# A change to a kernel

A Trainium2 kernel in raw Bass. Each change is traced through the code before it is run; then its result is given, and at the end why.

## The inputs

From the reference program:

~~~python
D_MODEL = 1024
BATCH = 1
SEQ = 256
DEPTH = 2
NORM_EPS = 1e-6
D_FF = 2816
FFN_RES_SCALE = 0.5
CONV_K = 4
SSD_HEADS = 16
SSD_HEAD_DIM = 64
SSD_WIDTH = SSD_HEADS * SSD_HEAD_DIM
SSD_GROUPS = 2
SSD_STATE = 128
SSD_CHUNK = 128
SSD_XBC = SSD_WIDTH + 2 * SSD_GROUPS * SSD_STATE
LRU_WIDTH = 1024
LRU_BLOCKS = 16
LRU_BLOCK_DIM = LRU_WIDTH // LRU_BLOCKS
LRU_C = 8.0
HYB_IN = SSD_WIDTH + SSD_XBC + SSD_HEADS + LRU_WIDTH + LRU_WIDTH
HYB_SPLITS = (SSD_WIDTH,
              SSD_WIDTH + SSD_XBC,
              SSD_WIDTH + SSD_XBC + SSD_HEADS,
              SSD_WIDTH + SSD_XBC + SSD_HEADS + LRU_WIDTH)
HYB_OUT = SSD_WIDTH + LRU_WIDTH
DIFF_HEADS = 8
DIFF_HEAD_DIM = 64
DIFF_WIDTH = DIFF_HEADS * 2 * DIFF_HEAD_DIM
Q_BLOCK = 128
ROPE_THETA = 500000.0
ROT_DIM = DIFF_HEAD_DIM // 4
N_EVEN = (DEPTH + 1) // 2
N_ODD = DEPTH // 2
kernel_name = "hybrid_ssd_rglru_diffattn_macaron"
~~~

The reference program's inputs, by name, type and shape:

~~~text
x: float32 [1, 256, 1024]
norm_ff1: float32 [2, 1024]
ffn1_gate: float32 [2, 1024, 2816]
ffn1_up: float32 [2, 1024, 2816]
ffn1_down: float32 [2, 2816, 1024]
norm_mix: float32 [2, 1024]
norm_ff2: float32 [2, 1024]
ffn2_gate: float32 [2, 1024, 2816]
ffn2_up: float32 [2, 1024, 2816]
ffn2_down: float32 [2, 2816, 1024]
hyb_w_in: float32 [1, 1024, 4624]
ssd_conv_w: float32 [1, 4, 1536]
ssd_conv_b: float32 [1, 1536]
ssd_dt_bias: float32 [1, 16]
ssd_a_log: float32 [1, 16]
ssd_d: float32 [1, 16]
ssd_norm: float32 [1, 1024]
lru_conv_w: float32 [1, 4, 1024]
lru_conv_b: float32 [1, 1024]
lru_w_ra: float32 [1, 16, 64, 64]
lru_b_ra: float32 [1, 1024]
lru_w_ix: float32 [1, 16, 64, 64]
lru_b_ix: float32 [1, 1024]
lru_lambda: float32 [1, 1024]
hyb_w_out: float32 [1, 2048, 1024]
dif_w_qkv: float32 [1, 1024, 3072]
dif_lq1: float32 [1, 64]
dif_lk1: float32 [1, 64]
dif_lq2: float32 [1, 64]
dif_lk2: float32 [1, 64]
dif_subln: float32 [1, 128]
dif_w_o: float32 [1, 1024, 1024]
final_norm: float32 [1024]
~~~

## The kernel

This version passes the check below. Parts that the changes do not touch are left out, as marked.

~~~python
import math
from contextlib import ExitStack
import numpy as np
import concourse.bass as bass
from concourse import mybir
P = 128
D, T, FF = 1024, 256, 2816
DT, FT = D // P, FF // P
TC = T // P
F32, F32R, BF16 = mybir.dt.float32, mybir.dt.float32r, mybir.dt.bfloat16
ALU, ACT, AX = mybir.AluOpType, mybir.ActivationFunctionType, mybir.AxisListType.X
EPS = 1e-6
# ... lines 13 to 17 left out
NX, NL = XBC // P, LW // P
HEADS, HD = 16, 64
AH = 8
COL_Z, COL_XBC, COL_DT = 0, 1024, 2560
COL_GATE, COL_XB = 2576, 3600
# ... lines 23 to 25 left out
PHASES = [("ffn", 0), ("hyb", 0), ("ffn", 1), ("ffn", 2), ("att", 0), ("ffn", 3)]
PAIRS = {"ffn": FT + DT, "hyb": 18 + DT, "att": 12 + DT // 2}
VEC, _at = {}, 0
for _name, _n in (("norm_ff1", 16), ("norm_mix", 16), ("norm_ff2", 16), ("final_norm", 8), ("ssd_conv_w", 4 * NX),
                  ("ssd_conv_b", NX), ("lru_conv_w", 4 * NL), ("lru_conv_b", NL), ("lru_b_ra", NL), ("lru_b_ix", NL),
                  ("lru_lambda", NL), ("ssd_norm", 8), ("ssd_d", 8), ("dif_subln", 1)):
    VEC[_name] = _at
# ... lines 33 to 39 stand in the diff
def norm_weight(phases, n):
    if n == len(phases):
        return VEC["final_norm"]
    kind, i = phases[n]
    if kind == "ffn":
        return VEC["norm_ff1" if i % 2 == 0 else "norm_ff2"] + DT * (i // 2)
    return VEC["norm_mix"] + DT * (0 if kind == "hyb" else 1)
def trunk(nc, a, out, phases=PHASES):
    ctx = ExitStack()
    with ctx:
        def sb(name, shape, dt=F32):
            return ctx.enter_context(nc.sbuf_tensor(name, shape, dt))
        def sem(name):
            return ctx.enter_context(nc.semaphore(name))
# ... lines 54 to 59 left out
        rb = sb("rb", [P, T])
# ... lines 61 to 66 left out
        arena = sb("arena", [P, 16272])
        small = sb("small", [P, 160])
        heads = sb("heads", [HEADS, 3])
        psum = ctx.enter_context(nc.psum_tensor("psum", [P, 8, 512], F32))
        banks = [psum[:, i, :] for i in range(8)]
        scores_ps = psum[:, 5:7, :]
        def cst(name):
            lo_, hi_ = CON[name]
            return con[:, lo_:hi_]
        ones = cst("ones")
# ... lines 77 to 84 left out
        s_blk = sem("s_blk")
# ... lines 86 to 97 left out
        s_rb = sem("s_rb")
# ... lines 99 to 109 left out
        for kind, _ in phases:
# ... lines 111 to 118 left out
        rb2 = rb[:].unsqueeze(1).to_broadcast([P, 2, T])
        def tile_of(buf, s, k):
            return buf[:, s, 0:k * P].rearrange("p (k m) -> p k m", k=k)
        def load(sp, b, s, src, k, ring_full=True):
            if ring_full and not (isinstance(b, int) and b < RING):
                sp.wait_ge(s_wlo, b - RING + 1)
            sp.dma_start(tile_of(raw, s, k), src).then_inc(s_raw[s], 16)
        def load_x(sp, i):
            tiles = slice(2 * i, 2 * i + 2)
            sp.dma_start(h[:, tiles, :], a["xT"].rearrange("(d p) t -> p d t", p=P)[:, tiles, :]).then_inc(s_x[i], 16)
        def split_hi(act, b, s, k, turn, ring_full=True):
            if ring_full and not (isinstance(b, int) and b < RING):
                act.wait_ge(s_blk, b - RING + 1)
            act.wait_ge(s_raw[s], turn * 16 + 16)
            act.activation(whi[:, s, 0:k * P], raw[:, s, 0:k * P], ACT.Copy).then_inc(s_whi, 1)
# ... lines 134 to 137 left out
        def multiply(pe, b, s, k, x, k0, acc, start=True, stop=True, need=None, part=None):
            hi, lo = tile_of(whi, s, k), tile_of(wlo, s, k)
# ... lines 140 to 147 left out
            for j in part or range(k):
                mm = pe.matmul(acc, lo[:, j, :], x[:, k0 + j, 0, :], start=False, stop=stop and j == k - 1)
            if j == k - 1:
                mm.then_inc(s_blk, 1)
        def multiply_wide(pe, b, s, k, x, k0, acc, start=True, stop=True, need=None):
            hi, lo = tile_of(whi, s, k), tile_of(wlo, s, k)
# ... lines 154 to 160 left out
            for j in range(k):
                mm = pe.matmul(acc[:, T:2 * T], lo[:, j, :], x[:, k0 + j, 0, :], start=False,
                               stop=stop and j == k - 1)
            mm.then_inc(s_blk, 1)
# ... lines 165 to 171 left out
        def both(pair):
            return banks[pair % 2][:, :].rearrange("p (g t) -> p g t", g=2)
# ... lines 174 to 176 left out
        def convert_lo(dve, pair, k, hi_of_second=False):
# ... lines 178 to 180 left out
            if hi_of_second:
                s = b % RING
                dve.wait_ge(s_blk, b - RING + 1)
# ... lines 184 to 186 left out
        def read_out(eng, pair):
            if pair < 0:
                return
            n = max(m for m in range(len(phases)) if first[m] <= pair)
            kind, j = phases[n][0], pair - first[n]
            inner = {"ffn": FT, "hyb": 18, "att": 12}[kind]
            if j >= inner:
# ... lines 194 to 201 stand in the diff
            else:
                eng.wait_ge(s_h, DT * (n - 1) + d + 1)
        def residual_hi(act, n, d):
            fresh(act, n, d)
            w = norm_weight(phases, n) + d
            if n == len(phases):
                act.activation(fin[:, d, :], h[:, d, :], ACT.Copy, scale=vec[:, w:w + 1]).then_inc(s_fw, 1)
                return
            act.activation(xn[:, d, 0, :], h[:, d, :], ACT.Copy, scale=vec[:, w:w + 1]).then_inc(s_xhi, 1)
# ... lines 211 to 219 left out
        xsq = arena[:, 4096:4096 + DT * T].rearrange("p (d t) -> p d t", d=DT)
        def input_squares(act, d):
            act.activation(xsq[:, d:d + 2, :], h[:, d:d + 2, :], ACT.Square).then_inc(s_xsq, 1)
        def input_sums(dve):
            dve.wait_ge(s_xsq, DT // 2)
            dve.tensor_tensor(xsq[:, 0:4, :], xsq[:, 0:4, :], xsq[:, 4:8, :], ALU.add).then_inc(s_xadd, 1)
            dve.wait_ge(s_xadd, 1)
            dve.tensor_tensor(xsq[:, 0:2, :], xsq[:, 0:2, :], xsq[:, 2:4, :], ALU.add).then_inc(s_xadd, 1)
            dve.wait_ge(s_xadd, 2)
            dve.tensor_tensor(sumsq[:], xsq[:, 0, :], xsq[:, 1, :], ALU.add).then_inc(s_xadd, 1)
        def squares_before(n):
            return n - 1
        def residual_square(pool, n, d):
# ... lines 233 to 242 left out
            pool.tensor_tensor(sumsq[:], sumsq[:], sq[:], ALU.add).then_inc(s_acc, 1)
# ... lines 244 to 246 left out
        def token_sums(pe, n):
# ... lines 248 to 256 left out
            mm = pe.matmul(sums_bank(n), ones, sumsq[:], start=True, stop=not end)
            if end:
                pe.wait_ge(s_sq, (DT - 1) * (squares_before(n) + 1))
                mm = pe.matmul(sums_bank(n), ones, sq[:], start=False, stop=True)
            mm.then_inc(s_stat, 1)
        def token_rms(act, n):
            act.wait_ge(s_stat, n + 1)
            if n:
                act.wait_ge(s_rb, n)
            act.activation(rms[:], sums_bank(n), ACT.Sqrt, scale=1.0 / D, bias=eps[:, 0:1]).then_inc(s_rms, 1)
        def token_scale(dve, n):
            dve.wait_ge(s_rms, n + 1)
            dve.reciprocal(rb[:], rms[:]).then_inc(s_rb, 1)
            dve.wait_ge(s_rb, n + 1)
        def add_residual(dve, n, d, acc, scale):
            dve.wait_ge(s_acc, DT * squares_before(n) + d + 1)
            dve.scalar_tensor_tensor(h[:, d, :], acc, scale, h[:, d, :], ALU.mult, ALU.add).then_inc(s_h, 1)
# ... lines 274 to 276 left out
        def ffn_sync(sp, n, i):
# ... lines 278 to 284 left out
            if n == 0:
                gate_up(0, False)
                sp.dma_start(con[:, 0:P], a["con"][:, 0:P]).then_inc(s_ones, 16)
                gate_up(1, True)
                sp.dma_start(con[:, P:NCON], a["con"][:, P:NCON]).then_inc(s_const, 16)
                sp.dma_start(heads[:], a["heads"]).then_inc(s_const, 16)
# ... lines 291 to 324 left out
        def ffn_scalar(act, n, i, before):
            p0, t0, hb = first[n], 2 * first[n] // RING, hidden_before(n)
            def corrections(p, g):
                act.wait_ge(s_blk, p * 2 + 2)
                act.activation(cor[:, g, :, :], wide_parts(g)[1], ACT.Copy).then_inc(s_cor, 1)
# ... lines 330 to 332 left out
            def hidden_hi(q, g, j):
                act.wait_ge(s_hu, q + 1)
                act.activation(hid[:, bass.ds(j, 1), 0, :].rearrange("p a t -> p (a t)"), hu[:, g, :],
                               ACT.Copy).then_inc(s_hhi, 1)
# ... lines 337 to 366 left out
        def ffn_vector(dve, n, i, before):
            p0, hb = first[n], hidden_before(n)
            def merge(p, q, g, early=False):
                dve.wait_ge(s_blk, p * 2 + 2)
# ... lines 371 to 373 left out
                dve.tensor_tensor(gu[:, g, :, :], wide_parts(g)[0], cor[:, g, :, :], ALU.add).then_inc(s_gu, 1)
            def normalize(q, g):
                dve.wait_ge(s_gu, q + 1)
                dve.tensor_tensor(gu[:, g, :, :], gu[:, g, :, :], rb2, ALU.mult).then_inc(s_gn, 1)
# ... lines 378 to 421 left out
        def down_out(dve, n, d):
            p = first[n] + FT + d
            dve.wait_ge(s_blk, 2 * p + 2)
# ... lines 425 to 427 left out
            dve.scalar_tensor_tensor(h[:, d, :], acc[:, T:2 * T], 0.5, h[:, d, :], ALU.mult, ALU.add).then_inc(s_hr, 1)
            dve.wait_ge(s_hr, hidden_before(n) // FT * DT + d + 1)
            dve.scalar_tensor_tensor(h[:, d, :], acc[:, 0:T], 0.5, h[:, d, :], ALU.mult, ALU.add).then_inc(s_h, 1)
# ... lines 431 to 434 left out
        s_pr = sem("s_pr")
# ... lines 436 to 502 left out
        ident, tri = cst("ident"), cst("tri")
# ... lines 504 to 510 left out
        CONV = [8, 9, 10, 11, 0, 1, 2, 3, 4, 5, 6, 7]
# ... lines 512 to 520 left out
        def hyb_weights(pool):
            pool.memset(arena[:, 7168:9216], 0.0).then_inc(s_zero, 1)
# ... lines 523 to 529 left out
        def hyb_sync(sp, n, i):
            b = 2 * first[n]
            w_in, w_out = a["hyb_w_in"][0], a["hyb_w_out"][0]
            cols = [COL_XBC + P * t for t in CONV] + [COL_XB + P * t for t in range(NL)]
# ... lines 534 to 541 left out
        def hyb_tensor(pe, n, i):
            p0 = first[n]
            def dt_product():
                pe.wait_ge(s_wdt, 1)
                for k in range(DT):
                    mm = pe.matmul(banks[3][0:HEADS, 0:T], wdt[:, k, :], h[:, k, :], start=k == 0, stop=k == DT - 1)
                mm.then_inc(s_dtp, 1)
            def rows_to_tokens():
                pe.wait_ge(s_cs, 1)
                for k, r in enumerate((DTR[:, 0:P], DTR[:, P:T], NCS[:, 0:P], NCS[:, P:T], ECS[:, 0:P])):
                    mm = pe.transpose(banks[3][:, 16 * k:16 * k + 16], r, ident[0:HEADS, 0:HEADS])
# ... lines 553 to 560 left out
            def x_to_tokens(g):
# ... lines 562 to 566 left out
                for c in range(TC):
                    for m in range(2):
                        mm = pe.transpose(banks[(4, 2)[g % 2]][:, (2 * c + m) * P:(2 * c + m + 1) * P],
# ... lines 570 to 598 left out
            def group_sums(g):
# ... lines 600 to 602 left out
                for c in range(TC):
                    for k in range(4):
                        mm = pe.matmul(banks[2 + g][:, T + c:T + c + 1],
                                       sz[:, 4 * g + k, c * P:(c + 1) * P], ones[:, 0:1], start=k == 0, stop=k == 3)
                mm.then_inc(s_ysum, 1)
            def group_scale(g):
# ... lines 609 to 611 left out
                for c in range(TC):
                    mm = pe.matmul(banks[2][:, c * P:(c + 1) * P], yrb[:, g, c:c + 1].to_broadcast([P, P]), ident,
                                   start=True, stop=True)
                mm.then_inc(s_ybc, 1)
            after = {s: [] for s in range(18)}
# ... lines 617 to 648 left out
        def hyb_scalar(act, n, i, before):
# ... lines 650 to 662 left out
            def softplus_exp():
# ... lines 664 to 667 left out
                act.activation(E_, E_, ACT.Exp, scale=-1.0).then_inc(s_spe, 1)
                act.activation(lt[1], lt[1], ACT.Exp, scale=-1.0).then_inc(s_spe, 1)
# ... lines 670 to 685 left out
            def decays_of_lru(k):
                act.wait_ge(s_gs, 8 * k + 8)
                for t in range(4 * k, 4 * k + 4):
                    act.activation(la[:, t % 4, :], lr[:, t % 4, :], ACT.Exp, scale=nlam8[:, t:t + 1]).then_inc(s_at, 1)
                act.wait_ge(s_at, 8 * k + 4)
                for t in range(4 * k, 4 * k + 4):
                    act.activation(lr[:, t % 4, :], lr[:, t % 4, :], ACT.Tanh, scale=lam8[:, t:t + 1]).then_inc(s_at, 1)
            def mult_of_lru(k):
                act.wait_ge(s_v, 3 * k + 2)
                act.activation(lr[:, :, :], lr[:, :, :], ACT.Sqrt, scale=SQRT_UP).then_inc(s_mu, 1)
            def silu_z(k):
                act.wait_ge(s_pr, 12 + 2 * k)
                v = sz[:, 4 * k:4 * k + 4, :]
                act.activation(v, v, ACT.Silu).then_inc(s_sz, 1)
            def gelu(k):
                act.wait_ge(s_pr, 15 + k)
                v = gate_of(k)
                act.activation(v, v, ACT.Gelu_apprx_tanh).then_inc(s_gl, 1)
            def lru_hi(k):
                act.wait_ge(s_yb, k + 1)
                for m in range(2):
                    act.activation(hid[:, 8 + 2 * k + m, 0, :], gate_of(k)[:, m, :], ACT.Copy).then_inc(s_bhi, 1)
# ... lines 708 to 711 left out
            def y_hi(t):
                act.wait_ge(s_yn, t + 1)
                act.activation(hid[:, t, 0, :], xbc[:, t, :], ACT.Copy).then_inc(s_yhi, 1)
# ... lines 715 to 753 left out
        def hyb_vector(dve, n, i, before):
            p0 = first[n]
            links = [0]
            def link(ins):
                ins.then_inc(s_sp, 1)
                links[0] += 1
                dve.wait_ge(s_sp, links[0])
            def scaled(j, dst):
                dve.wait_ge(s_blk, 2 * (p0 + j) + 2)
                dve.tensor_tensor(dst, both(p0 + j), rb2, ALU.mult).then_inc(s_pr, 1)
            def conv_taps(j):
                for k in (2, 1, 0):
                    for m in range(2):
# ... lines 767 to 773 left out
                        dve.scalar_tensor_tensor(o, pad[:, j % 2, m, k:k + T], column(name + "_w", k * step + c), o,
                                                 ALU.mult, ALU.add).then_inc(s_tap, 1)
# ... lines 776 to 781 left out
            def softplus_args():
                dve.wait_ge(s_dtp, 1)
                link(dve.tensor_tensor(X_, banks[3][0:HEADS, 0:T], rb[0:HEADS, :], ALU.mult))
                dve.tensor_scalar(X_, X_, heads[:, 0:1], None, ALU.add).then_inc(s_spx, 1)
                dve.tensor_scalar(lt[0], vec[:, VEC["lru_lambda"]:VEC["lru_lambda"] + NL], -1.0, None,
                                  ALU.mult).then_inc(s_spx, 1)
            def softplus_u():
                dve.wait_ge(s_spe, 5)
                dve.tensor_scalar(U_, E_, 1.0, None, ALU.add).then_inc(s_spu, 1)
                dve.tensor_scalar(lt[2], lt[1], 1.0, None, ALU.add).then_inc(s_spu, 1)
# ... lines 792 to 811 left out
            def sums_of_dt():
# ... lines 813 to 816 left out
                dve.tensor_scalar(ECS[:, 0:P], cs[:, 0:P], -1.0, cs[:, P - 1:P], ALU.mult, ALU.add).then_inc(s_cs, 1)
# ... lines 818 to 827 left out
            def take_x(g):
# ... lines 829 to 831 left out
                dst = xtok[:, :, 4 * g * HD:(4 * g + 4) * HD].rearrange("p c (q e) -> p c q e", q=4)
                dve.tensor_tensor(dst, src, dts.unsqueeze(3).to_broadcast([P, TC, 4, HD]), ALU.mult).then_inc(s_xt, 1)
# ... lines 834 to 844 left out
            def take_y(t):
                dve.wait_ge(s_y, 2 * t + 2)
                dve.scalar_tensor_tensor(xbc[:, t, :], xbc[:, t, :], column("ssd_d", t), banks[6][:, 0:T], ALU.mult,
                                         ALU.add).then_inc(s_yr, 1)
            def lru_mult2(k):
# ... lines 850 to 854 left out
                dve.scalar_tensor_tensor(lr[:, :, :], t, 1.0, lr[:, :, :], ALU.add, ALU.mult).then_inc(s_v, 1)
            def lru_scan(k):
# ... lines 857 to 860 left out
                for t in range(4 * k, 4 * k + 4):
                    dve.tensor_tensor_scan(lh[:, t, :], la[:, t % 4, :], li[:, t % 4, :], 0.0, ALU.mult,
                                           ALU.add).then_inc(s_hl, 1)
# ... lines 864 to 916 left out
            def read_pair(j):
                if j < 10:
                    scaled(j, pad[:, j % 2, :, 3:3 + T])
                elif j < 14:
                    scaled(j, sz[:, 2 * (j - 10):2 * (j - 10) + 2, :])
                else:
                    gate_scaled(j - 14)
# ... lines 924 to 941 left out
            def out_tile(d, between=lambda: None):
                p = p0 + 18 + d
                dve.wait_ge(s_blk, 2 * (p0 + 18) + OUT_BLOCKS.index((d, 1)) + 1)
# ... lines 945 to 976 left out
            lru_ix(1)
            gate_y(3)
        s_lamin = sem("s_lamin")
        s_lam = sem("s_lam")
# ... lines 981 to 989 stand in the diff
        s_mx = sem("s_mx")
        s_nm = sem("s_nm")
        s_exp = sem("s_exp")
        s_at1 = sem("s_at1")
        s_tr = sem("s_tr")
        s_ats = sem("s_ats")
        s_vtp = sem("s_vtp")
        s_vt = sem("s_vt")
# ... lines 998 to 1000 left out
        s_orb = sem("s_orb")
        s_on = sem("s_on")
        s_ot = sem("s_ot")
        s_ohi = sem("s_ohi")
        s_olo = sem("s_olo")
# ... lines 1006 to 1017 stand in the diff
        ats = places["ats"].rearrange("p (h k) -> p h k", h=AH)
        vf = places["vf"].rearrange("p (b k) -> p b k", b=2)
# ... lines 1020 to 1029 stand in the diff
        def out_acc(n, k):
# ... lines 1031 to 1044 stand in the diff
                load(sp, b, b % RING, wo[:, d * P:(d + 1) * P].rearrange("(k p) m -> p k m", p=P), DT)
                b += 1
        def att_tensor(pe, n, i):
            p0 = first[n]
# ... lines 1049 to 1060 stand in the diff
                    pe.wait_ge(s_mask, 4)
                else:
                    pe.wait_ge(s_exp, 4 * t)
                for c in range(2):
                    pe.matmul(banks[5 + c][:, 0:W3], maskb[:, 0:P], maskb[:, P:P + W3], start=True, stop=False)
                for rows, cols, at_, to in ((0, P, 0, P), (P, T, P, W3)):
                    for c in range(2):
                        q, k = (qr[64 * c:64 * c + 64, t % 2, g, :] for g in range(2))
                        mm = pe.matmul(banks[5 + c][:, at_:to], q[:, rows:rows + P], k[:, 0:cols], start=False,
# ... lines 1070 to 1092 stand in the diff
                pe.wait_ge(s_vt, i + 1)
# ... lines 1094 to 1103 stand in the diff
                    v0, v1 = (vt[:, c, t * P:t * P + P] for c in range(TC))
                    pe.matmul(o[:, 0:P], ats[:, t, 0:P], v0, start=True, stop=True)
                    pe.matmul(o[:, P:T], ats[:, t, P:T], v0, start=True, stop=False)
                    mm = pe.matmul(o[:, P:T], ats[:, t, T:W3], v1, start=False, stop=True)
                mm.then_inc(s_o, 1)
# ... lines 1109 to 1134 stand in the diff
                    b = 2 * (p0 + j) + m
                    multiply(pe, b, b % RING, DT, xn, 0, half(p0 + j, m),
                             need=(lambda t: pe.wait_ge(s_xlo, DT * n + t + 1)) if j + m == 0 else None)
                if j == 0:
                    token_sums(pe, n)
                for task in after[j]:
                    task()
            def out_block(k, part=None):
# ... lines 1143 to 1173 stand in the diff
                for qb, (lo, hi) in enumerate(QB):
                    for c in range(2):
                        k = 2 * qb + c
                        act.activation(pr[:, t % 2, c, lo:hi], banks[5 + c][:, lo:hi], ACT.Exp, scale=0.125,
                                       bias=nm[:, t % 2, k:k + 1], accum_out=sm[:, t % 2, k:k + 1]).then_inc(s_exp, 1)
# ... lines 1179 to 1188 stand in the diff
                    act.wait_ge(s_orb, i - 1)
                for k in range(4):
                    act.activation(squares[:, i % 2, k, :], banks[O_BANK[i]][:, k * P:(k + 1) * P], ACT.Square,
                                   accum_out=oss[:, i % 2, k:k + 1]).then_inc(s_osq, 1)
                act.wait_ge(s_osq, 4 * i + 4)
                act.activation(orms[:, i % 2, :], oss[:, i % 2, :], ACT.Sqrt, scale=1.0 / P,
                               bias=eps[:, 0:1]).then_inc(s_orms, 1)
            def output_hi(i):
                act.wait_ge(s_ot, i + 1)
# ... lines 1198 to 1225 stand in the diff
            for s in (14, 15):
                convert_hi(act, p0 + s, DT)
                for m in range(2):
                    residual_hi(act, n + 1, 2 * (s - 14) + m)
            return [lambda: [residual_hi(act, n + 1, d) for d in (4, 5)],
                    lambda: [residual_hi(act, n + 1, d) for d in (6, 7)]]
        def att_vector(dve, n, i, before):
            p0 = first[n]
            def lambda_products():
                dve.wait_ge(s_lamin, 16)
                dve.tensor_tensor(lprod, lamin[:, 0:2], lamin[:, 2:4], ALU.mult).then_inc(s_lam, 1)
                dve.tensor_copy(maskb[:, 0:P], ident).then_inc(s_mask, 1)
                for at_ in (P, P + T):
                    dve.tensor_copy(maskb[:, at_:at_ + P], cst("neg")).then_inc(s_mask, 1)
                dve.memset(maskb[:, 2 * P:3 * P], 0.0).then_inc(s_mask, 1)
            def lambda_value():
                dve.wait_ge(s_lame, 1)
                dve.tensor_tensor(lam, lexp[:, 0:1], lexp[:, 1:2], ALU.subtract).then_inc(s_lam, 1)
                dve.wait_ge(s_lam, 2)
                dve.tensor_scalar(lam, lam, LAMBDA_INIT, None, ALU.add).then_inc(s_lam, 1)
# ... lines 1246 to 1265 stand in the diff
            def maxima(t):
                dve.wait_ge(s_sc, t + 1)
                for qb, (lo, hi) in enumerate(QB):
                    dve.tensor_reduce(mx[:, t % 2, 2 * qb:2 * qb + 2], scores_ps[:, :, lo:hi], AX,
                                      ALU.max).then_inc(s_mx, 1)
# ... lines 1271 to 1277 stand in the diff
                    dve.wait_ge(s_at1, c[0])
# ... lines 1279 to 1295 stand in the diff
                dve.wait_ge(s_orb, i + 1)
                if i >= 2:
                    dve.wait_ge(s_ot, i - 1)
                dve.tensor_tensor(on[:, i % 2, :, :], banks[O_BANK[i]][:, :].rearrange("p (k e) -> p k e", k=4),
                                  orb[:, i % 2, :].unsqueeze(2).to_broadcast([P, 4, P]), ALU.mult).then_inc(s_on, 1)
            def output_lo(i):
                dve.wait_ge(s_ohi, i + 1)
                dve.scalar_tensor_tensor(hid[:, 2 * i:2 * i + 2, 1, :],
# ... lines 1304 to 1336 stand in the diff
            output_lo(3)
            def out_pair(e, between=lambda: None):
                p = p0 + 12 + e
                dve.wait_ge(s_blk, 2 * p + 2)
                for m in range(2):
                    add_residual(dve, n, 2 * e + m, out_acc(n, 2 * e + m), 1.0)
                between()
                for m in range(2):
                    residual_lo(dve, n + 1, 2 * e + m)
            for s in (14, 15):
# ... lines 1347 to 1358 stand in the diff
        def _(sp):
            load_x(sp, 0)
            sp.dma_start(vec[:], a["vec"]).then_inc(s_vec, 16)
            for i in range(1, DT // 2):
                load_x(sp, i)
            for n, (kind, i) in enumerate(phases):
                {"ffn": ffn_sync, "hyb": hyb_sync, "att": att_sync}[kind](sp, n, i)
            for d in range(0, DT, 2):
                sp.wait_ge(s_fin, d // 2 + 1)
                sp.dma_start(out.rearrange("(d p) t -> p d t", p=P)[:, d:d + 2, :], fin[:, d:d + 2, :]
                             ).then_inc(s_out, 16)
            sp.wait_ge(s_out, 16 * DT // 2)
        @block.tensor
        def _(pe):
            pe.wait_ge(s_warm, 1)
            for _ in range(WARM):
                pe.matmul(banks[7][:, 0:T], rb[:, 0:P], rb[:], start=True, stop=True)
            for n, (kind, i) in enumerate(phases):
                {"ffn": ffn_tensor, "hyb": hyb_tensor, "att": att_tensor}[kind](pe, n, i)
            token_sums(pe, last)
        @block.scalar
        def _(act):
            act.wait_ge(s_eps, 1)
            act.activation(small[:, 0:1], eps[:, 0:1], ACT.Sqrt).then_inc(s_table, 1)
            act.wait_ge(s_vec, 16)
            before = [lambda: residual_hi(act, 0, 0), lambda: None]
            for n, (kind, i) in enumerate(phases):
                before = {"ffn": ffn_scalar, "hyb": hyb_scalar, "att": att_scalar}[kind](act, n, i, before)
# ... lines 1387 to 1390 left out
        def _(dve):
            dve.memset(eps[:], EPS).then_inc(s_eps, 1)
            dve.memset(rb[:], 0.0).then_inc(s_warm, 1)
            dve.wait_ge(s_vec, 16)
            before = [lambda: residual_lo(dve, 0, 0), lambda: None]
            for n, (kind, i) in enumerate(phases):
                before = {"ffn": ffn_vector, "hyb": hyb_vector, "att": att_vector}[kind](dve, n, i, before)
# ... lines 1398 to 1400 left out
            for d in range(0, DT, 2):
                dve.wait_ge(s_fw, d + 2)
                dve.tensor_tensor(fin[:, d:d + 2, :], fin[:, d:d + 2, :], rb2, ALU.mult).then_inc(s_fin, 1)
        @block.gpsimd
        def _(pool):
            for n in range(len(phases) + 1):
                for d in range(DT) if n else ():
                    residual_square(pool, n, d)
                if n == 0:
                    pool.wait_ge(s_gu, 4)
                    if any(kind == "hyb" for kind, _ in phases):
                        hyb_weights(pool)
                    pool.dma_start(lamin, a["lam"]).then_inc(s_lamin, 16)
                if n < len(phases) and phases[n][0] != "ffn":
                    {"hyb": hyb_gpsimd, "att": att_gpsimd}[phases[n][0]](pool, n)
MATRICES = ["ffn1_gate", "ffn1_up", "ffn1_down", "ffn2_gate", "ffn2_up", "ffn2_down", "hyb_w_in", "hyb_w_out",
            "dif_w_qkv", "dif_w_o", "lru_w_ra", "lru_w_ix"]
def tables():
    con = np.zeros((P, NCON), np.float32)
    def put(name, v):
        con[:, CON[name][0]:CON[name][1]] = v
    put("ident", np.eye(P))
    put("ones", 1.0)
    put("tri", np.triu(np.ones((P, P))))
    put("neg", np.triu(np.full((P, P), MASKED), 1))
    hd, rot = 64, 16
    half = rot // 2
# ... lines 1428 to 1441 stand in the diff
def kernel(**inputs):
    import numpy as _np
    import concourse.bacc as _bacc
    from concourse import mybir as _mybir
# ... lines 1446 to 1450 left out
    rows += [_np.repeat(x["ssd_d"].reshape(-1), HD).reshape(-1, P), x["dif_subln"].reshape(-1, P)]
    arrays = {
# ... lines 1453 to 1455 left out
        "lam": _np.ascontiguousarray(_np.stack([x[k][0] for k in ("dif_lq1", "dif_lq2", "dif_lk1", "dif_lk2")], axis=1)),
# ... lines 1457 to 1461 left out
    args = {k: nc.dram_tensor(f"in_{k}", v.shape, _mybir.dt.from_np(v.dtype), kind="ExternalInput").ap()
            for k, v in arrays.items()}
    out = nc.dram_tensor("out_h", (D, T), _mybir.dt.float32, kind="ExternalOutput").ap()
# ... lines 1465 to 1467 left out
~~~

## The check

Each version is built for the chip and then run in the instruction-level simulator with its race detector on. The run must end, and the outputs must be finite and agree with the reference within bounds. A version can fail by a data race, a semaphore race, a deadlock, NaN or inf, wrong values, a read of memory that it has not written, or a refusal by the build. The simulator fills memory that was never written with NaN and refuses most reads of bytes that still belong to an earlier tile.

## Change 1, to the kernel above

~~~diff
--- before.py
+++ after.py
@@ -33,7 +33,7 @@
     _at += _n
 NVEC = _at
 CON, _at = {}, 0
-for _name, _n in (("ones", P), ("ident", P), ("tri", P), ("neg", P), ("rot", P), ("cos", T), ("sin", T)):
+for _name, _n in (("ones", P), ("ident", P), ("tri", P), ("neg", P), ("cos", T), ("sin", T)):
     CON[_name] = (_at, _at + _n)
     _at += _n
 NCON = _at
@@ -194,8 +194,12 @@
                 eng.wait_ge(s_h, DT * n + (j - inner + 1) * (2 if kind == "att" else 1))
             elif kind == "ffn":
                 eng.wait_ge(s_gu, hidden_before(n) + j + 1)
+            elif kind == "hyb":
+                eng.wait_ge(s_pr, j + 1)
+            elif j < AH:
+                eng.wait_ge(s_qraw, j + 1)
             else:
-                eng.wait_ge(s_pr if kind == "hyb" else s_qkv, j + 1)
+                eng.wait_ge(s_vraw, j - AH + 1)
         def fresh(eng, n, d):
             if n == 0:
                 eng.wait_ge(s_x[d // 2], 16)
@@ -981,9 +985,14 @@
         s_lamp = sem("s_lamp")
         s_lame = sem("s_lame")
         s_mask = sem("s_mask")
-        s_qkv = sem("s_qkv")
-        s_rot = sem("s_rot")
         s_t1 = sem("s_t1")
+        s_qraw = sem("s_qraw")
+        s_vraw = sem("s_vraw")
+        s_rbt = sem("s_rbt")
+        s_rtok = sem("s_rtok")
+        s_rope = sem("s_rope")
+        s_qt = [sem(f"s_qt{i}") for i in range(2)]
+        s_qz = sem("s_qz")
         s_t2 = sem("s_t2")
         s_qr = sem("s_qr")
         s_sc = sem("s_sc")
@@ -1006,12 +1015,15 @@
         W3 = 3 * P
         places, at = {}, 0
         for name, size in (("qk", 4 * T), ("t1", 2 * T), ("t2", 2 * T), ("qr", 4 * T), ("pr", 4 * W3), ("aa", 2 * W3),
-                           ("tmp", W3), ("ats", AH * W3), ("vf", 4 * T), ("vt", TC * D), ("on", 4 * T), ("squares", 4 * T)):
+                           ("tmp", W3), ("ats", AH * W3), ("vf", 4 * T), ("vt", TC * D), ("on", 4 * T), ("squares", 4 * T),
+                           ("qt", 4 * T), ("maskb", T), ("rope", 2 * T)):
             places[name] = arena[:, at:at + size]
             at += size
         qk = places["qk"].rearrange("p (b g t) -> p b g t", b=2, g=2)
         t1, t2 = (places[x].rearrange("p (g t) -> p g t", g=2) for x in ("t1", "t2"))
-        qr = places["qr"].rearrange("p (b g t) -> p b g t", b=2, g=2)
+        qr, qt = (places[x].rearrange("p (b g t) -> p b g t", b=2, g=2) for x in ("qr", "qt"))
+        rb_cos, rb_sin = (places["rope"][:, k * T:(k + 1) * T] for k in range(2))
+        rtok = small[:, 66:68]
         pr = places["pr"].rearrange("p (b c k) -> p b c k", b=2, c=2)
         aa = places["aa"].rearrange("p (b k) -> p b k", b=2)
         tmp = places["tmp"]
@@ -1020,10 +1032,9 @@
         vt = places["vt"].rearrange("p (c e) -> p c e", c=TC)
         on, squares = (places[x].rearrange("p (b k e) -> p b k e", b=2, k=4) for x in ("on", "squares"))
         oss, orms, orb = (small[:, 42 + 8 * k:50 + 8 * k].rearrange("p (b k) -> p b k", b=2) for k in range(3))
-        O_BANK, OT_BANK = (2, 2, 2, 5), (3, 3, 3, 6)
-        maskb = arena[:, 14976:15232].bitcast(BF16)
+        O_BANK, OT_BANK, VT_BANK = (2, 2, 6, 2), (3, 3, 3, 5), (4, 4, 4, 5)
+        maskb = places["maskb"].bitcast(BF16)
         mx, nm, sm, rc = (small[:, 8 * k:8 * k + 8].rearrange("p (b k) -> p b k", b=2) for k in range(4))
-        rl = small[:, 32:36].rearrange("p (b k) -> p b k", b=2)
         lam, wsub, lprod, lexp = small[:, 36:37], small[:, 37:38], small[0:64, 38:40], small[:, 40:42]
         lamin = small[0:64, 146:150]
         QB = [(0, P), (P, W3)]
@@ -1031,14 +1042,23 @@
             if k < 4:
                 return (half(first[n] + 12, 0), half(first[n] + 13, 0), banks[4][:, 0:T], banks[7][:, 0:T])[k]
             return half(first[n] + 12 + k // 2, k % 2)
-        def v_pair(i):
-            return i if i < 2 else AH + i
+        def turn(sp, t):
+            sp.wait_ge(s_qraw, t + 1)
+            if t < 2:
+                sp.wait_ge(s_qz, 1)
+            else:
+                sp.wait_ge(s_t2, t - 1)
+            for c in (0, HD):
+                for to, at_ in ((c, c + 8), (c + 8, c)):
+                    sp.dma_start(qt[to:to + 8, t % 2, :, :], qk[at_:at_ + 8, t % 2, :, :]).then_inc(s_qt[t % 2], 16)
         def att_sync(sp, n, i):
             b = 2 * first[n]
             w, wo = a["dif_w_qkv"][0], a["dif_w_o"][0]
             cols = [c for t in range(AH) for c in (P * t, D + P * t)]
-            cols = [2 * D + P * t for t in range(4)] + cols + [2 * D + P * t for t in range(4, AH)]
-            for c in cols:
+            cols += [2 * D + P * t for t in range(AH)]
+            for j, c in enumerate(cols):
+                if j % 2 == 0 and j >= 8:
+                    turn(sp, j // 2 - 4)
                 load(sp, b, b % RING, w[:, c:c + P].rearrange("(k p) m -> p k m", p=P), DT)
                 b += 1
             for d in range(DT):
@@ -1049,12 +1069,12 @@
             def lambda_sums():
                 pe.wait_ge(s_lam, 1)
                 pe.matmul(banks[3][:, 0:2], ones[0:64, :], lprod, start=True, stop=True).then_inc(s_lamp, 1)
-            def turn(t):
-                pe.wait_ge(s_qkv, t + 3)
-                if t:
-                    pe.wait_ge(s_t2, t)
-                pe.matmul(banks[4][:, :], cst("rot"), qk[:, t % 2, :, :].rearrange("p g t -> p (g t)"), start=True,
-                          stop=True).then_inc(s_rot, 1)
+            def scale_to_tokens():
+                pe.wait_ge(s_rb, n + 1)
+                for c in range(TC):
+                    mm = pe.matmul(banks[3][:, 2 + c:3 + c], rb[:, c * P:(c + 1) * P], ident[:, 0:1], start=True,
+                                   stop=True)
+                mm.then_inc(s_rbt, 1)
             def scores(t):
                 pe.wait_ge(s_qr, t + 1)
                 if t == 0:
@@ -1070,23 +1090,21 @@
                                        stop=to == W3)
                 mm.then_inc(s_sc, 1)
             def weights_turned(t):
-                pe.wait_ge(s_at1, 6 * t + 6)
+                pe.wait_ge(s_at1, 5 * t + 5)
                 if t:
                     pe.wait_ge(s_ats, t)
                 for k in range(3):
                     mm = pe.transpose(banks[7][:, k * P:k * P + P], aa[:, t % 2, k * P:k * P + P], ident)
                 mm.then_inc(s_tr, 1)
             def v_turned(i):
-                pe.wait_ge(s_qkv, v_pair(i) + 1)
-                if i == 0:
-                    pe.wait_ge(s_lame, 1)
-                elif i == 2:
-                    pe.wait_ge(s_t2, AH)
-                else:
+                pe.wait_ge(s_vraw, i + 1)
+                if i == 3:
+                    pe.wait_ge(s_exp, 4 * AH)
+                elif i:
                     pe.wait_ge(s_vt, i)
                 for c in range(TC):
                     for m in range(2):
-                        mm = pe.transpose(banks[3 + i // 2][:, (2 * c + m) * P:(2 * c + m + 1) * P],
+                        mm = pe.transpose(banks[VT_BANK[i]][:, (2 * c + m) * P:(2 * c + m + 1) * P],
                                           vf[:, i % 2, m * T + c * P:m * T + c * P + P], ident)
                 mm.then_inc(s_vtp, 1)
             def outputs(i):
@@ -1094,10 +1112,10 @@
                 pe.wait_ge(s_ats, 2 * i + 2)
                 if i == 0:
                     pe.wait_ge(s_rms, n + 1)
-                elif i < 3:
-                    pe.wait_ge(s_on, i)
+                elif i == 2:
+                    pe.wait_ge(s_exp, 4 * AH)
                 else:
-                    pe.wait_ge(s_exp, 4 * AH)
+                    pe.wait_ge(s_on, (i + 1) // 2)
                 for m in range(2):
                     t = 2 * i + m
                     o = banks[O_BANK[i]][:, m * T:(m + 1) * T]
@@ -1109,26 +1127,26 @@
             def outputs_turned(i):
                 pe.wait_ge(s_on, i + 1)
                 if i == 0:
-                    pe.wait_ge(s_vt, 2)
+                    pe.wait_ge(s_lame, 1)
+                    pe.wait_ge(s_rtok, 1)
                 elif i < 3:
                     pe.wait_ge(s_olo, i)
+                else:
+                    pe.wait_ge(s_vt, 4)
                 for k in range(4):
                     mm = pe.transpose(banks[OT_BANK[i]][:, k * P:(k + 1) * P], on[:, i % 2, k, :], ident)
                 mm.then_inc(s_ot, 1)
             after = {s: [] for s in range(12)}
-            after[0] += [lambda_sums]
+            after[1] += [lambda_sums, scale_to_tokens]
+            after[11] += [lambda: outputs_turned(0)]
             for t in range(AH):
-                if t < 6:
-                    after[t + 6] += [lambda t=t: weights_turned(t)]
+                after[t + 4] += [lambda t=t: weights_turned(t)]
             for t in range(AH):
-                after[t + 4] += [lambda t=t: scores(t)]
-            for t in range(AH):
-                after[t + 3] += [lambda t=t: turn(t)]
-            after[1] += [lambda: v_turned(0)]
-            after[2] += [lambda: v_turned(1)]
-            after[8] += [lambda: outputs(0)]
-            after[10] += [lambda: outputs(1), lambda: outputs_turned(0)]
-            after[11] += [lambda: v_turned(2), lambda: outputs_turned(1)]
+                after[t + 2] += [lambda t=t: scores(t)]
+            for i in range(3):
+                after[i + 9] += [lambda i=i: v_turned(i)]
+            after[10] += [lambda: outputs(0)]
+            after[11] += [lambda: outputs(1)]
             for j in range(12):
                 read_out(pe, p0 + j - 2)
                 for m in range(2):
@@ -1143,31 +1161,36 @@
                 b = 2 * (p0 + 12) + k
                 if part is None or part[0] == 0:
                     if k == 2:
-                        pe.wait_ge(s_vt, 4)
-                    elif k != 3:
+                        pe.wait_ge(s_vt, 3)
+                    elif k == 3:
+                        pe.wait_ge(s_ats, AH)
+                    else:
                         read_out(pe, p0 + (10, 11, 0, 0, 12, 12, 13, 13)[k])
                 multiply(pe, b, b % RING, DT, hid, 0, out_acc(n, k),
                          need=(lambda t: pe.wait_ge(s_olo, t // 2 + 1)) if k == 0 else None, part=part)
-            out_block(0, range(0, 4))
+            out_block(0, range(0, 2))
             v_turned(3)
-            out_block(1, range(0, 4))
-            weights_turned(6)
+            out_block(1, range(0, 2))
             outputs(2)
-            out_block(2, range(0, 4))
-            weights_turned(7)
+            out_block(2, range(0, 2))
+            outputs_turned(1)
+            out_block(3, range(0, 2))
             outputs(3)
             outputs_turned(2)
+            for k in range(4):
+                out_block(k, range(2, 4))
             outputs_turned(3)
-            for k in range(3):
+            for k in range(4):
                 out_block(k, range(4, 6))
-            for k in range(3):
+            for k in range(4):
                 out_block(k, range(6, 8))
-            for k in range(3, DT):
+            for k in range(4, DT):
                 out_block(k)
         def att_scalar(act, n, i, before):
             p0 = first[n]
             def lambda_exp():
                 act.wait_ge(s_lamp, 1)
+                act.wait_ge(s_rbt, 1)
                 act.activation(lexp, banks[3][:, 0:2], ACT.Exp).then_inc(s_lame, 1)
             def exponentials(t):
                 act.wait_ge(s_nm, t + 1)
@@ -1179,10 +1202,28 @@
             def take_weights(t):
                 act.wait_ge(s_tr, t + 1)
                 act.activation(ats[:, t, :], banks[7][:, 0:W3], ACT.Copy).then_inc(s_ats, 1)
+            def take_scale():
+                act.wait_ge(s_rbt, 1)
+                act.activation(rtok, banks[3][:, 2:2 + TC], ACT.Copy).then_inc(s_rtok, 1)
+            def take_qk(t):
+                act.wait_ge(s_blk, 2 * (p0 + t) + 2)
+                if t >= 2:
+                    act.wait_ge(s_qt[t % 2], 64 * (t // 2))
+                    act.wait_ge(s_t1, t - 1)
+                act.activation(qk[:, t % 2, :, :], both(p0 + t), ACT.Copy).then_inc(s_qraw, 1)
             def take_v(i):
+                act.wait_ge(s_blk, 2 * (p0 + AH + i) + 2)
+                if i >= 2:
+                    act.wait_ge(s_vtp, i - 1)
+                act.activation(vf[:, i % 2, :].rearrange("p (g t) -> p g t", g=2), both(p0 + AH + i),
+                               ACT.Copy).then_inc(s_vraw, 1)
+            def scale_v(i):
                 act.wait_ge(s_vtp, i + 1)
-                act.activation(vt[:, :, i * T:(i + 1) * T], banks[3 + i // 2][:, :].rearrange("p (c e) -> p c e", c=TC),
-                               ACT.Copy).then_inc(s_vt, 1)
+                act.wait_ge(s_rtok, 1)
+                for c in range(TC):
+                    ins = act.activation(vt[:, c, i * T:(i + 1) * T], banks[VT_BANK[i]][:, c * T:(c + 1) * T], ACT.Copy,
+                                         scale=rtok[:, c:c + 1])
+                ins.then_inc(s_vt, 1)
             def output_rms(i):
                 act.wait_ge(s_o, i + 1)
                 if i >= 2:
@@ -1198,28 +1239,33 @@
                 act.activation(hid[:, 2 * i:2 * i + 2, 0, :], banks[OT_BANK[i]][:, :].rearrange("p (m t) -> p m t", m=2),
                                ACT.Copy, scale=wsub).then_inc(s_ohi, 1)
             todo = {s: [] for s in range(14)}
-            todo[2] += [lambda_exp]
-            todo[3] += [lambda: take_v(0)]
-            todo[4] += [lambda: take_v(1)]
-            todo[13] += [lambda: output_hi(1), lambda: take_v(2)]
-            for t in range(6):
-                todo[t + 8] += [lambda t=t: take_weights(t)]
+            todo[2] += [lambda_exp, take_scale]
             for t in range(AH):
-                todo[t + 6] += [lambda t=t: exponentials(t)]
-            todo[10] += [lambda: output_rms(0)]
-            todo[12] += [lambda: output_hi(0), lambda: output_rms(1)]
+                todo[t + 2] += [lambda t=t: take_qk(t)]
+            for t in range(AH):
+                todo[t + 4] += [lambda t=t: exponentials(t)]
+            for t in range(AH):
+                todo[t + 6] += [lambda t=t: take_weights(t)]
+            for i in range(3):
+                todo[i + 10] += [lambda i=i: take_v(i)]
+            for i in range(3):
+                todo[i + 11] += [lambda i=i: scale_v(i)]
+            todo[12] += [lambda: output_rms(0)]
+            todo[13] += [lambda: output_rms(1)]
             for s in range(14):
                 if s < 2:
                     before[s]()
+                if s == 13:
+                    take_v(3)
+                    output_hi(0)
                 convert_hi(act, p0 + s, DT)
                 if s == 1:
                     token_rms(act, n)
                 for task in todo[s]:
                     task()
-            take_weights(6)
-            take_v(3)
+            scale_v(3)
+            output_hi(1)
             output_rms(2)
-            take_weights(7)
             output_rms(3)
             output_hi(2)
             output_hi(3)
@@ -1246,20 +1292,19 @@
                 dve.tensor_scalar(wsub, vec[:, VEC["dif_subln"]:VEC["dif_subln"] + 1], 1.0 - LAMBDA_INIT, None,
                                   ALU.mult).then_inc(s_lam, 1)
                 dve.wait_ge(s_lam, 4)
-            def scaled(j, dst):
-                dve.wait_ge(s_blk, 2 * (p0 + j) + 2)
-                dve.tensor_tensor(dst, both(p0 + j), rb2, ALU.mult).then_inc(s_qkv, 1)
-            def qk_scaled(t):
-                if t >= 2:
-                    dve.wait_ge(s_t1, t - 1)
-                    dve.wait_ge(s_rot, t - 1)
-                scaled(t + 2, qk[:, t % 2, :, :])
+            def rope_tables():
+                dve.tensor_tensor(rb_cos, rb[:], cst("cos"), ALU.mult).then_inc(s_rope, 1)
+                dve.tensor_tensor(rb_sin, rb[:], cst("sin"), ALU.mult).then_inc(s_rope, 1)
+                dve.wait_ge(s_rope, 2)
             def rope(t):
-                dve.wait_ge(s_rot, t + 1)
-                dve.tensor_tensor(t2, banks[4][:, :].rearrange("p (g t) -> p g t", g=2),
-                                  cst("sin").unsqueeze(1).to_broadcast([P, 2, T]), ALU.mult).then_inc(s_t2, 1)
+                dve.wait_ge(s_qraw, t + 1)
+                dve.tensor_tensor(t1, qk[:, t % 2, :, :], rb_cos.unsqueeze(1).to_broadcast([P, 2, T]),
+                                  ALU.mult).then_inc(s_t1, 1)
+                dve.wait_ge(s_qt[t % 2], 64 * (t // 2 + 1))
+                dve.tensor_tensor(t2, qt[:, t % 2, :, :], rb_sin.unsqueeze(1).to_broadcast([P, 2, T]),
+                                  ALU.mult).then_inc(s_t2, 1)
+                dve.wait_ge(s_t1, t + 1)
                 dve.wait_ge(s_t2, t + 1)
-                dve.wait_ge(s_t1, t + 1)
                 if t >= 2:
                     dve.wait_ge(s_sc, t - 1)
                 dve.tensor_tensor(qr[:, t % 2, :, :], t1, t2, ALU.add).then_inc(s_qr, 1)
@@ -1271,7 +1316,7 @@
                 dve.wait_ge(s_mx, 2 * t + 2)
                 dve.tensor_scalar(nm[:, t % 2, :], mx[:, t % 2, :], -0.125, None, ALU.mult).then_inc(s_nm, 1)
             def head_weights(t):
-                c = [6 * t]
+                c = [5 * t]
                 def link(ins):
                     ins.then_inc(s_at1, 1)
                     c[0] += 1
@@ -1279,17 +1324,13 @@
                 b = t % 2
                 dve.wait_ge(s_exp, 4 * t + 4)
                 link(dve.reciprocal(rc[:, b, :], sm[:, b, :]))
-                link(dve.tensor_scalar(rl[:, b, :], rc[:, b, 1:4:2], lam, None, ALU.mult))
                 if t >= 2:
                     dve.wait_ge(s_tr, t - 1)
                 for qb, (lo, hi) in enumerate(QB):
-                    link(dve.tensor_scalar(tmp[:, lo:hi], pr[:, b, 1, lo:hi], rl[:, b, qb:qb + 1], None, ALU.mult))
+                    link(dve.tensor_scalar(tmp[:, lo:hi], pr[:, b, 1, lo:hi], rc[:, b, 2 * qb + 1:2 * qb + 2], lam,
+                                           ALU.mult, ALU.mult))
                     link(dve.scalar_tensor_tensor(aa[:, b, lo:hi], pr[:, b, 0, lo:hi], rc[:, b, 2 * qb:2 * qb + 1],
                                                   tmp[:, lo:hi], ALU.mult, ALU.subtract))
-            def v_scaled(i):
-                if i >= 2:
-                    dve.wait_ge(s_vtp, i - 1)
-                scaled(v_pair(i), vf[:, i % 2, :].rearrange("p (g t) -> p g t", g=2))
             def output_norm(i):
                 dve.wait_ge(s_orms, i + 1)
                 dve.reciprocal(orb[:, i % 2, :], orms[:, i % 2, :]).then_inc(s_orb, 1)
@@ -1304,33 +1345,29 @@
                                          banks[OT_BANK[i]][:, :].rearrange("p (m t) -> p m t", m=2), wsub,
                                          hid[:, 2 * i:2 * i + 2, 0, :].bitcast(F32), ALU.mult,
                                          ALU.subtract).then_inc(s_olo, 1)
-            def read_pair(j):
-                if 2 <= j < 2 + AH:
-                    qk_scaled(j - 2)
-                else:
-                    v_scaled(j if j < 2 else j - AH)
             todo = {s: [] for s in range(14)}
             todo[0] += [lambda_products]
             todo[2] += [lambda_value]
-            todo[13] += [lambda: output_lo(1)]
             for t in range(AH):
-                todo[t + 6] += [lambda t=t: maxima(t)]
+                todo[t + 4] += [lambda t=t: maxima(t)]
             for t in range(AH):
-                todo[t + 5] += [lambda t=t: rope(t)]
+                todo[t + 3] += [lambda t=t: rope(t)]
             for t in range(AH):
-                todo[t + 6] += [lambda t=t: head_weights(t)]
-            todo[10] += [lambda: output_norm(0)]
-            todo[12] += [lambda: output_lo(0), lambda: output_norm(1)]
+                todo[t + 4] += [lambda t=t: head_weights(t)]
+            todo[12] += [lambda: output_norm(0)]
+            todo[13] += [lambda: output_norm(1)]
             for s in range(14):
                 if s < 2:
                     before[s]()
-                if s >= 2:
-                    read_pair(s - 2)
+                if s == 13:
+                    output_lo(0)
                 convert_lo(dve, p0 + s, DT)
                 if s == 1:
                     token_scale(dve, n)
+                    rope_tables()
                 for task in todo[s]:
                     task()
+            output_lo(1)
             output_norm(2)
             output_norm(3)
             output_lo(2)
@@ -1347,12 +1384,7 @@
                 out_pair(s - 14, lambda: convert_lo(dve, p0 + s, DT))
             return [lambda: out_pair(2), lambda: out_pair(3)]
         def att_gpsimd(pool, n):
-            for t in range(AH):
-                pool.wait_ge(s_qkv, t + 3)
-                if t:
-                    pool.wait_ge(s_qr, t)
-                pool.tensor_tensor(t1, qk[:, t % 2, :, :], cst("cos").unsqueeze(1).to_broadcast([P, 2, T]),
-                                   ALU.mult).then_inc(s_t1, 1)
+            pool.memset(places["qt"], 0.0).then_inc(s_qz, 1)
         last = len(phases)
         block = ctx.enter_context(nc.Block())
         @block.sync
@@ -1428,14 +1460,12 @@
     inv = np.float32(500000.0) ** (-np.arange(0, rot, 2, dtype=np.float32) / np.float32(rot))
     ang = np.arange(T, dtype=np.float32)[:, None] * inv[None, :].astype(np.float32)
     cos, sin = np.ones((P, T), np.float32), np.zeros((P, T), np.float32)
-    turn = np.zeros((P, P), np.float32)
     for c in range(P // hd):
         for r in range(half):
             lo, hi = c * hd + r, c * hd + half + r
             cos[lo] = cos[hi] = np.cos(ang[:, r])
             sin[lo] = sin[hi] = np.sin(ang[:, r])
-            turn[hi, lo], turn[lo, hi] = -1.0, 1.0
-    put("rot", turn)
+            sin[lo] = -sin[lo]
     put("cos", cos)
     put("sin", sin)
     return con
~~~

### Trace

1. The hunks in order:
   - `CON`: "rot" is removed, so `NCON` shrinks by 128 columns.
   - `read_out`: att pairs 0..7 wait on `s_qraw`, pairs 8..11 on `s_vraw`.
   - Semaphores: `s_qkv` and `s_rot` go; eight others come.
   - Arena: `qt`, `maskb`, `rope` are added; `rtok = small[:, 66:68]`; `rl` goes.
   - Bank tables are now O (2,2,6,2), OT (3,3,3,5), VT (4,4,4,5).
   - Sync: `turn` sends four DMAs per head; the V columns move last.
   - TensorE: `scale_to_tokens` is added, `scores` and `weights_turned` move two steps earlier, and the output blocks 0..3 are cut into parts of two.
   - ScalarE: `take_qk`, `take_v`, `scale_v`, `take_scale`.
   - VectorE: `rope_tables`, `t1` and five links in `head_weights`.
   - GpSimd: only a memset of `qt`. Tables: `sin[lo]` is negated.

2. Arena. The old places sum to 1024+512+512+1024+1536+768+384+3072+1024+2048+1024+1024 = 13952. `qt` ends at 14976, `maskb` at 15232 (its old place) and `rope` at 15744, below 16272. In `small`, `orb` ends at 66, so 66:68 is clear of the printed att names.

3. Rotation values. The old matmul gave out[lo] = -x[hi], out[hi] = x[lo]. Now `qt[0:8]` takes `qk[8:16]` and `qt[8:16]` takes `qk[0:8]`, likewise at 64, and the sign is in `sin[lo] = -sin[lo]`. The chained assignment copies into two rows, so `hi` keeps its sign. Scaling by rb after the rotation is equivalent, since rb is per token.

4. Are all `qt` rows written before `rope(0)` reads 128 partitions? The DMAs write 32 rows and the memset the rest. `turn(0)` and `turn(1)` wait `s_qz` 1 before their DMAs; `rope` waits `s_qt` 64. The chain memset, DMA, VectorE covers every row. The memset itself comes after pool's squares for n = 4, hence after the earlier residuals.

5. `s_qt` counts. Each turn adds 4·16 = 64. `rope(0)` and `rope(1)` wait for 64, `rope(7)` for 256 on `s_qt[1]`. Can turn t+2 feed a wait meant for turn t? It needs `s_qraw` t+3, and `take_qk(t+2)` first waits `s_qt` 64·((t+2)//2), so turn t is complete. The Trainium skill's DMA page warns about two transfers in flight on one semaphore; here every wait is for the full sum of the four. `qk` reuse is guarded by that wait and `s_t1` t-1; `qt` reuse by `s_t2` t-1.

6. Does the sync queue lock up? `turn(t)` stands before load j = 2t+8, i.e. pair t+4. It needs `take_qk(t)` at ScalarE step t+2, which needs loads through pair t+2, already issued. `rope(t)` at VectorE step t+3 needs pair t+3 loaded (before the turn). At the end, `turn(7)` is at j = 22, wants `s_qraw` 8 from ScalarE step 9, and `rope(7)` is at step 10. No cycle.

7. `t1` and `t2` WAR. Before `rope(t)` in step t+3 stands `maxima(t-1)`, which waits `s_sc` t; `scores(t-1)` waited `s_qr` t. The add of t-1 is therefore finished. The new add waits both `s_t1` and `s_t2`. `rope_tables` ends with `wait_ge(s_rope, 2)`.

8. Bank 3. `scale_to_tokens` gives out[token] = rb[0, token], columns 2:4; `start=True` clears bits, not data, so columns 0:2 survive. Might ScalarE read 0:2 while TensorE writes 2:4? `lambda_exp` waits `s_rbt`. `outputs_turned(0)` waits `s_lame` and `s_rtok`. TensorE's after[1] needs `s_rb` from VectorE step 1, which does not wait for it.

9. `head_weights`: one reciprocal plus 2·2 links = 5, so `5 * t` and `5 * t + 5` agree. The old `rl` columns were rc 1 and 3; `2 * qb + 1` gives the same. The two pointer scalars `rc` and `lam` are both fp32, and two such scalars must share one dtype. `s_lam` 4 was waited at step 2.

10. Middle and last pairs. after[9]: `weights_turned(5)` needs `s_ats` 5 (ScalarE step 10, after `exponentials(6)`, whose scores came at after[8]); `scores(7)` needs `rope(7)`, step 10; `v_turned(0)` needs `take_v(0)`, step 10, pair 8 done. after[10]: `s_vt` 1 comes from `scale_v(0)` at step 11, after `exponentials(7)`. after[11]: `outputs_turned(0)` needs `s_on` 1 from step 12, fed by `output_rms(0)` and `s_o` 1 of after[10]. `weights_turned(7)` needs `s_ats` 7, step 12; `outputs(1)` needs `s_on` 1, which frees bank 2.

11. Tail. `out_block(0)` needs `s_vraw` 3 and `s_olo` 1; ScalarE and VectorE give `output_hi(0)`/`output_lo(0)` at the head of step 13, before converting pair 13. Is RING large enough to hold blocks 24..27? RING is not printed, but the old code also converted pair 13 before `output_hi(1)`, while block 24 waited for all outputs; it passed, so four slots exist.
   - `v_turned(3)` in bank 5 waits `s_exp` 32; `outputs(2)` in bank 6 likewise.
   - Block 2 in bank 4 waits `s_vt` 3; block 3 in bank 7 waits `s_ats` 8.
   - `outputs(3)` in bank 2 waits `s_on` 2, the norm of output 1. `outputs_turned(3)` in bank 5 waits `s_vt` 4.
   - ScalarE's order `scale_v(3)`, `output_hi(1)`, `output_rms(2)`, `output_rms(3)` needs `s_vtp` 4, `s_ot` 2, `s_o` 3, 4, all issued before TensorE needs later results.
   Blocks 0..3 finish in order in part 6:8, so `s_blk` keeps its meaning. The flag lines of `multiply` are left out; parts still run j upwards from 0.

12. V data. `vf` is (head, token); the transpose puts (2c+m)·128 in the bank, so columns c·T..(c+1)·T are chunk c, heads 2i, 2i+1, scaled by `rtok[:, c]`. `take_v(3)` waits `s_vtp` 2 before reusing vf slot 1.

13. `scale_v` increments `s_vt` only on the second activation. Could the first be unfinished? The PSUM page of the Trainium skill calls ScalarE's queue strict FIFO and puts updates on instruction completion. It does not literally state completion order between two activations, so some doubt stays; both stream through one pipe in issue order, and nothing between them depends on the other's result.

14. No fault is found. The riskiest new access is the DMA swap into `qt`, closed by `s_qz`, the full 64 of `s_qt` and `s_t2`; next is the single increment in `scale_v`. Left-out lines (RING, `multiply`) leave a remainder of risk. The forecast is a pass.

Verdict before the run: it passes the check (chance of passing: 83 in 100).

### Result

The version passed the check. It also gave the right result on a Trainium2 chip.

## Why change 1 passed

A near version failed with a data race:

~~~text
PsumBankConflict: PSUM bank conflict (core 0): Activation READ(psum) and the earlier PE WRITE(psum) both use PSUM bank 3, partitions 0-31, and nothing orders them: the earlier instruction is PE instruction #4648 and engine Activation is only synchronized with PE instructions through #4646.
Prior Instruction I-3637 :  PE Matmult out=[dt.float32@psum_set+1539:[[4096, 128], [1, 1]]] in=[dt.float32@con_set+128:[[1024, 128], [1, 1]], dt.float32@rb_set+128:[[256, 128], [1, 128]]] start_tensor_calc=True stop_tensor_calc=True tile_size=(128, 128) tile_position=(0, 0)  update:S[s_rbt]++1
[cut]
~~~

From that version to this one (the hunks that bear on the fault; 7 others are left out):

~~~diff
--- before.py
+++ after.py
@@ -1192,4 +1191,5 @@
             def lambda_exp():
                 act.wait_ge(s_lamp, 1)
+                act.wait_ge(s_rbt, 1)
                 act.activation(lexp, banks[3][:, 0:2], ACT.Exp).then_inc(s_lame, 1)
             def exponentials(t):
~~~

The easiest place to break is PSUM bank 3. `after[1]` issues `lambda_sums`, which writes columns 0:2 and increments `s_lamp`. Directly after it comes `scale_to_tokens`, whose two matmuls write columns 2 and 3 and increment `s_rbt` once, on the second. `lambda_exp` reads `banks[3][:, 0:2]`. The columns are disjoint, but bank and partitions are shared.

The near version's `lambda_exp` waited only for `s_lamp`. Its message names PE #4648 as writing bank 3 at offset 1539, which is 3·512 + 3, from `rb` at 128, with `update:S[s_rbt]++1`: the c = 1 matmul. Activation was synchronized only through #4646, likely the `lambda_sums` matmul. The message prints no read operand, so `lambda_exp` is the likely reader; `take_scale` already waited for `s_rbt`.

This version adds `act.wait_ge(s_rbt, 1)` before the Exp. TensorE then does not write bank 3 until `outputs_turned(0)`, which waits for `s_lame` and `s_rtok`. The rule is in the message and in the PSUM page of the Trainium skill: two engines must be ordered by bank and 32-partition quadrant, not by address, and the page says that on trn2 a read against a TensorE write collides even at disjoint columns. The near version on the chip was not run.

The trace in hindsight. Step 8 decided it: it asked whether ScalarE could read columns 0:2 while TensorE writes 2:4 and closed this with the `s_rbt` wait, the line whose absence failed the near version. The arena sum 13952, the end 15744, the five links and the 64 per turn all recount. Step 11 rested on left-out lines: `RING` was inferred from the old order, and the flag lines of `multiply` are unseen. The pass agrees with both for this kernel. Step 13's doubt about the single `s_vt` increment is settled for the simulator's race detector by the pass; the correct chip run shows no harm there. Step 14 ranked the swap into `qt` as the riskiest access, and did not rank bank 3.

To carry over. When a change adds TensorE writes to spare columns of a PSUM bank that ScalarE already reads, check that the reader waits for the last of those writes, or that the writes wait for the reader, since on trn2 the order is needed by bank and quadrant even where the columns are disjoint.
